# A change to a kernel

A Trainium2 kernel in Tile. Each change is traced through the code before it is run; then its result is given, and at the end why.

## The reference

~~~python
import math
import jax, jax.numpy as jnp
from jax import lax
import numpy as np
D_MODEL = 1024
BATCH = 1
SEQ = 2048
DEPTH = 1
MEM_LEN = 256
ATT_WIDTH = D_MODEL // 2
HEAD_DIM = 64
N_ATT_HEADS = ATT_WIDTH // HEAD_DIM
CONV_WIDTH = D_MODEL - ATT_WIDTH
CONV_K = 3
DILATED_PATTERNS = ((128, 1), (512, 4), (2048, 16))
N_MEM_HEADS = 4
MEM_HEAD_DIM = D_MODEL // N_MEM_HEADS
D_FF = 4 * D_MODEL
NORM_EPS = 1e-6
NEG_INF = -1e30
IN_COLS = 3 * ATT_WIDTH + 3 * CONV_WIDTH
kernel_name = "hybrid_dilated_attn_shortconv_block"
def rms_norm(x, g):
    xf = x.astype(jnp.float32)
    y = xf * lax.rsqrt(jnp.mean(xf * xf, axis=-1, keepdims=True) + NORM_EPS)
    return (y * g.astype(jnp.float32)).astype(x.dtype)
def dilated_window_attention(q, k, v, window, dilation):
    b, s, h, e = q.shape
    steps = window // dilation
    span = steps * dilation
    s_pad = -(-s // span) * span
    nb = s_pad // span
    pad = ((0, 0), (0, s_pad - s), (0, 0), (0, 0))
    def blocks(t):
        return jnp.pad(t, pad).reshape(b, nb, steps, dilation, h, e)
    def with_prev(t):
        prev = jnp.pad(t, ((0, 0), (1, 0), (0, 0), (0, 0), (0, 0), (0, 0)))[:, :-1]
        return jnp.concatenate([prev, t], axis=2)
    qb = blocks(q)
    kk = with_prev(blocks(k))
    vv = with_prev(blocks(v))
    scale = 1.0 / math.sqrt(e)
    scores = jnp.einsum('bnqrhe,bnkrhe->bnrhqk', qb, kk).astype(jnp.float32) * scale
    i = jnp.arange(steps)[:, None]
    j = jnp.arange(2 * steps)[None, :]
    band = (j >= i) & (j <= i + steps)
    has_prev = (jnp.arange(nb) > 0)[:, None, None]
    valid = band[None] & (has_prev | (j[None] >= steps))
    scores = jnp.where(valid[None, :, None, None], scores, NEG_INF)
    lse = jax.nn.logsumexp(scores, axis=-1)
    p = jnp.exp(scores - lse[..., None]).astype(v.dtype)
    o = jnp.einsum('bnrhqk,bnkrhe->bnqrhe', p, vv)
    o = o.reshape(b, s_pad, h, e)[:, :s]
    lse = jnp.transpose(lse, (0, 1, 4, 2, 3)).reshape(b, s_pad, h)[:, :s]
    return o, lse
def short_gated_conv(bg, cg, xc, conv_w):
    u = cg * xc
    up = jnp.pad(u, ((0, 0), (CONV_K - 1, 0), (0, 0)))
    s = u.shape[1]
    conv = sum(up[:, tap:tap + s] * conv_w[tap] for tap in range(CONV_K))
    return bg * conv
def hybrid_mixer(h, w_in, conv_w, g_attn_out, g_conv_out, w_out):
    b, s, _ = h.shape
    proj = h @ w_in
    q, k, v, bg, cg, xc = jnp.split(proj, 6, axis=-1)
    q = q.reshape(b, s, N_ATT_HEADS, HEAD_DIM)
    k = k.reshape(b, s, N_ATT_HEADS, HEAD_DIM)
    v = v.reshape(b, s, N_ATT_HEADS, HEAD_DIM)
    outs, lses = [], []
    for window, dilation in DILATED_PATTERNS:
        o, lse = dilated_window_attention(q, k, v, window, dilation)
        outs.append(o)
        lses.append(lse)
    mix_w = jax.nn.softmax(jnp.stack(lses, axis=0), axis=0)
    attn = jnp.einsum('pbsh,pbshe->bshe', mix_w, jnp.stack(outs, axis=0).astype(jnp.float32))
    attn = attn.astype(h.dtype).reshape(b, s, ATT_WIDTH)
    conv = short_gated_conv(bg, cg, xc, conv_w)
    merged = jnp.concatenate([rms_norm(attn, g_attn_out), rms_norm(conv, g_conv_out)], axis=-1)
    return merged @ w_out
def memory_cross_attention(h, mem_n, w_q_mem, w_kv_mem, w_o_mem):
    b, s, _ = h.shape
    q = (h @ w_q_mem).reshape(b, s, N_MEM_HEADS, MEM_HEAD_DIM)
    kv = mem_n @ w_kv_mem
    k, v = jnp.split(kv, 2, axis=-1)
    k = k.reshape(b, MEM_LEN, N_MEM_HEADS, MEM_HEAD_DIM)
    v = v.reshape(b, MEM_LEN, N_MEM_HEADS, MEM_HEAD_DIM)
    scores = jnp.einsum('bshe,bmhe->bhsm', q, k).astype(jnp.float32) / math.sqrt(MEM_HEAD_DIM)
    p = jax.nn.softmax(scores, axis=-1).astype(v.dtype)
    o = jnp.einsum('bhsm,bmhe->bshe', p, v).reshape(b, s, D_MODEL)
    return o @ w_o_mem
def squared_relu_mlp(h, w_up, w_down):
    a = jax.nn.relu(h @ w_up)
    return (a * a) @ w_down
def setup_inputs(seed: int = 0) -> dict:
    key = jax.random.key(seed)
    ks = jax.random.split(key, 17)
    f32 = jnp.float32
    def dense(k, fan_in, shape, gain=1.0):
        return jax.random.normal(k, shape, f32) * (gain * fan_in ** -0.5)
    def gain(k, n):
        return 1.0 + 0.02 * jax.random.normal(k, (n,), f32)
    return {
        "x": jax.random.normal(ks[0], (BATCH, SEQ, D_MODEL), f32),
        "mem": jax.random.normal(ks[1], (BATCH, MEM_LEN, D_MODEL), f32),
        "g_mix": gain(ks[2], D_MODEL),
        "w_in": dense(ks[3], D_MODEL, (D_MODEL, IN_COLS)),
        "conv_w": dense(ks[4], CONV_K, (CONV_K, CONV_WIDTH)),
        "g_attn_out": gain(ks[5], ATT_WIDTH),
        "g_conv_out": gain(ks[6], CONV_WIDTH),
        "w_out": dense(ks[7], D_MODEL, (D_MODEL, D_MODEL), 0.5),
        "g_xattn": gain(ks[8], D_MODEL),
        "g_mem": gain(ks[9], D_MODEL),
        "w_q_mem": dense(ks[10], D_MODEL, (D_MODEL, D_MODEL)),
        "w_kv_mem": dense(ks[11], D_MODEL, (D_MODEL, 2 * D_MODEL)),
        "w_o_mem": dense(ks[12], D_MODEL, (D_MODEL, D_MODEL), 0.5),
        "g_mlp": gain(ks[13], D_MODEL),
        "w_up": dense(ks[14], D_MODEL, (D_MODEL, D_FF)),
        "w_down": dense(ks[15], D_FF, (D_FF, D_MODEL), 0.5),
        "g_final": gain(ks[16], D_MODEL),
    }
def reference(x, mem, g_mix, w_in, conv_w, g_attn_out, g_conv_out, w_out,
              g_xattn, g_mem, w_q_mem, w_kv_mem, w_o_mem,
              g_mlp, w_up, w_down, g_final):
    for _ in range(DEPTH):
        x = x + hybrid_mixer(rms_norm(x, g_mix), w_in, conv_w, g_attn_out, g_conv_out, w_out)
        x = x + memory_cross_attention(rms_norm(x, g_xattn), rms_norm(mem, g_mem),
                                       w_q_mem, w_kv_mem, w_o_mem)
        x = x + squared_relu_mlp(rms_norm(x, g_mlp), w_up, w_down)
    return rms_norm(x, g_final)
_drawn_inputs = setup_inputs
def setup_inputs(seed=0):
    import zlib
    import numpy as np
    out = dict(_drawn_inputs(seed))
    spreads = {}
    factors = {'g_mix': 3.424,
     'g_attn_out': 8.0,
     'g_conv_out': 8.0,
     'g_xattn': 8.0,
     'g_mem': 8.0,
     'g_mlp': 4.941,
     'g_final': 2.866}
    for name, (base, spread) in spreads.items():
        noise = np.random.default_rng([zlib.crc32(name.encode()), seed]).standard_normal(out[name].shape)
        drawn = base * np.exp(spread * noise) if base else spread * noise
        out[name] = __import__('jax').numpy.asarray(drawn.astype(out[name].dtype))
    for name, factor in factors.items():
        out[name] = (out[name] * factor).astype(out[name].dtype)
    return out
~~~

## The kernel

This version passes the check below. Parts that the changes do not touch are left out, as marked.

~~~python
import concourse.bass as bass
from concourse import mybir
F32 = mybir.dt.float32
F32R = mybir.dt.float32r
AF = mybir.ActivationFunctionType
OP = mybir.AluOpType
AX = mybir.AxisListType
PSUM = bass.MemoryType.PSUM
T, D, FF, J = 2048, 1024, 4096, 256
KC = D // 128
NTB = T // 512
HT = 1024
EPS = 1e-6
NEG = -1e30
NPAGE, NW, NS = 20, 6, 10
def f(ap):
    return ap.bitcast(F32)
class Later:
    def __init__(self):
        self.t, self.n, self.todo = 0, 0, []
    def at(self, d, fn, *args):
        self.todo.append((self.t + d, self.n, fn, args))
        self.n += 1
    def tick(self):
        self.t += 1
        due = sorted(x for x in self.todo if x[0] <= self.t)
        self.todo = [x for x in self.todo if x[0] > self.t]
        for _, _, fn, args in due:
            fn(*args)
    def flush(self):
        while self.todo:
            self.tick()
def body(tc, a, out):
    with tc.manual_schedule():
        _body(tc, a, out)
def _body(tc, a, out):
    nc = tc.nc
    pe, dve, act, pool, sp = nc.tensor, nc.vector, nc.scalar, nc.gpsimd, nc.sync
    cp = tc.alloc_tile_pool(name="const", bufs=1)
    dp = tc.alloc_tile_pool(name="dram", bufs=1, space=bass.MemoryType.DRAM)
    mp = tc.alloc_tile_pool(name="main", bufs=1)
    pp = tc.alloc_tile_pool(name="psum", bufs=1, space=PSUM)
    lt = Later()
    later, tick = lt.at, lt.tick
    def page(shape, dt=F32):
        return mp.tile(shape, dt, name="pg", tag="pg", bufs=NPAGE)
    def w4(shape, dt=F32):
        return mp.tile(shape, dt, name="w4", tag="w4", bufs=NW)
    def s2(shape, dt=F32):
        return mp.tile(shape, dt, name="s2", tag="s2", bufs=NS)
    def bank(shape=(128, 512)):
        return pp.tile(list(shape), F32, name="ps", tag="ps", bufs=8)
    def const(name, shape):
        t = cp.tile(shape, F32, name=name)
        sp.dma_start(t, a[name])
        return t
    vd = dp.tile([3, T, 512], F32, name="vd")
    qkd = dp.tile([4, 4, 128, T], F32, name="qkd")
    bgd = dp.tile([NTB, 128, 4, 512], F32, name="bgd")
    ud = dp.tile([2, 128, 4, 512], F32, name="ud")
    cvd = dp.tile([4, 128, T], F32, name="cvd")
    atd = dp.tile([4, 128, T], F32, name="atd")
    x1d = dp.tile([KC, 128, T], F32, name="x1d")
    aqd = dp.tile([2, 2, 128, 4, 512], F32, name="aqd")
    wbd = dp.tile([2, 2, 128, 4, 512], F32, name="wbd")
    ptd = dp.tile([2, 2, 2, 128, 4, 512], F32, name="ptd")
    x2d = dp.tile([KC, 128, T], F32, name="x2d")
    memd = dp.tile([128, KC, J], F32, name="memd")
    mzd = dp.tile([4, 2, 3, 2, T], F32, name="mzd")
    btd = dp.tile([4, 3, 2, T], F32, name="btd")
    def split(hi, lo, src, eng=None):
        act.activation(hi, src, AF.Copy)
        (eng or dve).tensor_tensor(lo, src, f(hi), OP.subtract)
    def mm3(ps, items):
        n = len(items)
        for i, (wh, wl, xh, xl) in enumerate(items):
            pe.matmul(ps, wh, xh, start=i == 0, stop=False)
            pe.matmul(ps, wh, xl, start=False, stop=False)
            pe.matmul(ps, wl, xh, start=False, stop=i == n - 1)
    def rsqrt(dst, src, n, width):
        tmp = cp.tile([128, 32], F32, name="tmp", bufs=2)
        ms, s, r, t = (tmp[:, i * n:(i + 1) * n] for i in range(4))
        dve.tensor_scalar(ms, src, 1.0 / width, EPS, OP.mult, OP.add)
        act.activation(s, ms, AF.Sqrt)
        dve.reciprocal(r, s)
        dve.tensor_tensor(t, r, r, OP.mult)
        dve.tensor_tensor(t, t, ms, OP.mult)
        dve.tensor_scalar(t, t, -0.5, 1.5, OP.mult, OP.add)
        dve.tensor_tensor(dst, r, t, OP.mult)
    def rows(acc):
        st = bank()
        n = acc.shape[1] // 128
        for j in range(n):
            pe.matmul(st[:, j:j + 1], acc[:, j * 128:j * 128 + 128], ones, start=True, stop=True)
        return st[:, :n]
    def bcast(r):
        rb = bank()
        n = r.shape[1]
        for j in range(n):
            pe.transpose(rb[:, j * 128:j * 128 + 128], r[:, j:j + 1].to_broadcast([128, 128]), ident)
        return rb[:, :n * 128]
    def rvec():
        return cp.tile([128, 8], F32, name="rvec", bufs=4)
    def addsq(acc, c, eng=None):
        if acc is None:
            acc = s2([128, c.shape[1]])
            act.activation(acc, c, AF.Square)
            return acc
        sq = s2([128, c.shape[1]])
        act.activation(sq, c, AF.Square)
        (eng or pool).tensor_tensor(acc, acc, sq, OP.add)
        return acc
    class Weights:
        def __init__(self, srcs, deep):
            self.srcs, self.deep, self.raw, self.hl = srcs, deep, {}, {}
        def load(self, i):
            if i >= len(self.srcs) or i in self.raw:
                return
            i -= i % 2
            t = page([128, 2, KC, 128])
            for j in range(2):
                self.raw[i + j] = t[:, j]
                sp.dma_start(t[:, j], self.srcs[i + j].rearrange("p (k c) -> p k c", k=KC))
        def split(self, i):
            if i < len(self.srcs) and i not in self.hl:
                self.load(i)
                self.hl[i] = w4([128, KC, 128], F32R), w4([128, KC, 128], F32R)
                for j, e in enumerate((dve if i else pool, pool)):
                    split(*(t_[:, 4 * j:4 * j + 4] for t_ in (*self.hl[i], self.raw[i])), e)
        def get(self, i):
            for d in range(2 + self.deep):
                self.split(i + d)
            for d in range(2, 5):
                self.load(i + d)
            return self.hl[i]
    order = (1, 2, 6, 7, 4, 5, 3)
    QUAD = [(0, 0), (0, 1), (1, 0), (1, 1)]
    DST = {1: (0, 0), 2: (0, 0), 6: (0, 1), 7: (1, 1), 4: (1, 0), 5: (1, 1), 3: (0, 1)}
    DONE = (2, 4, 5, 3)
    KIND = ["ux", "qk"] * 2 + [None] * 2 + ["w", "w", "s", "s", "o", "o"] + ["up", "down"] * 8
    NS_ = len(KIND)
    KEEP = [kd in ("ux", "qk", "up") for kd in KIND]
    BQ = [{} for g in range(NS_)]
    WQ, WP, OP_, S2_, TS, C = {}, {}, {}, {}, {}, {}
    LOOK = 4
    bk, pss, OUT = {}, {}, {}
    WSUM = ({3: (-2, -1, 4, 5), 2: (-2, -1, 4, 5), 1: (14, 15, 16, 17), 4: (18, 19, 20, 21)},
            {3: (-2, -1, 2, 4), 2: (-2, 0, 3, 5), 1: (10, 13, 14, 17), 4: (18, 19, 20, 21)})
    OSUM = ({3: (0, 1, 2, 3), 2: (0, 1, 2, 3), 4: (6, 7, 8, 9), 1: (10, 11, 12, 13)},
# ... lines 150 to 165 left out
    def w_hi(n):
        g, r = divmod(n, 28)
        p, m = order[r // 4], r % 4
        src = S2_[m] if p in (6, 3) else WQ[g, *{1: (0, 0), 2: (0, 1), 7: (0, 0), 4: (1, 1), 5: (1, 0)}[p]][:, m]
        WP[n] = t_ = w4([128, 2, 4, 128], F32R)
        hi, lo = (t_[:, l].rearrange("p k c -> p (k c)") for l in range(2))
        act.activation(hi, src, AF.Copy)
        WP["lo", n] = lo, src, hi
    def w_lo(n, eng):
        lo, src, hi = WP.pop(("lo", n))
        eng.tensor_tensor(lo, src, f(hi), OP.subtract)
    def w_sum(g, i, m):
        a11, a12, a21, a22 = (WQ[g, i_, j][:, m] for i_, j in QUAD)
        if i == 3:
            dve.tensor_tensor(a11, a11, a21, OP.subtract)
        if i == 2:
            S2_[m] = s2([128, 512])
            dve.tensor_tensor(S2_[m], a22, a11, OP.subtract)
        if i == 1:
            dve.tensor_tensor(a21, a21, a22, OP.add)
        if i == 4:
            dve.tensor_tensor(S2_[m], a12, S2_[m], OP.subtract)
    def o_sum(g, i, k):
        b11, b12, b21, b22 = (BQ[g][q][:, k] for q in QUAD)
        if KEEP[g]:
            x, y, op = {3: (b12, b11, OP.subtract), 4: (b21, b12, OP.subtract), 1: (b22, b12, OP.subtract)}[i]
            to = TS[g, i, k] = s2([128, 512])
        else:
            x, y, op, to = {3: (b22, b12, OP.subtract, b12), 2: (b11, b12, OP.add, b11),
                            4: (b21, b11, OP.subtract, b21), 1: (b22, b11, OP.subtract, b11)}[i]
        dve.tensor_tensor(to, x, y, op)
# ... lines 197 to 210 left out
    def o_lo(o, k, eng):
        lo, src, hi = OP_.pop(("lo", o, k))
        eng.tensor_tensor(lo, src, f(hi), OP.subtract)
    plan, post = {}, {}
    def put(n, *job):
        plan.setdefault(n, []).append(job)
    def after(n, *job):
        post.setdefault(n, []).append(job)
    def w_eng(n):
        g = n // 28
        return dve if n % 4 == 1 and (KIND[g] in ("ux", "up", "down") and g != 19 or g == 10) else pool
    steps = [n for n in range(NS_ * 28) if KIND[n // 28]]
    W0 = 6 * 28
    for n in steps:
        put(W0 + (-2, -1, 0, 0)[n - W0] if W0 <= n < W0 + 4 else n - LOOK, w_hi, n)
        if n % 4 == 0:
            for k in range(4):
                put(n - 4 + k // 2, o_hi, n // 4, k)
    for n in steps:
        put(W0 + (-1, 0, 0, 1)[n - W0] if W0 <= n < W0 + 4 else n - LOOK + 1, w_lo, n, w_eng(n))
        if n % 4 == 0:
            for k in range(4):
                put(n - 3 + k // 2, o_lo, n // 4, k, dve)
    for g in range(NS_):
        if KIND[g]:
            for fn, tab in ((w_sum, WSUM[KEEP[g]]), (o_sum, OSUM[KEEP[g]])):
                for i, ds in tab.items():
                    for m, d in enumerate(ds):
                        if g == 6 and i in (2, 3):
                            d = (1, 2, 4, 5)[m] if fn is w_sum else (3, 3, 4, 4)[m]
                        put(28 * g + d, fn, g, i, m)
        if KIND[g] and g + 1 < NS_ and KIND[g + 1]:
            for d, q in ((13, (0, 0)), (19, (1, 1)), (21, (1, 0)), (22, (0, 1))):
                after(28 * g + d, w_load, g + 1, *q)
    def ahead(n):
        for fn, *args in plan.pop(n, ()):
            fn(*args)
    def behind(n):
        for fn, *args in post.pop(n, ()):
            fn(*args)
    def done(n):
        g, r = divmod(n, 28)
        OUT[KIND[g]](g, order[r // 4], r % 4, pss.pop(n))
    def step(n, prev=True):
        if prev:
            done(n - 1)
        ahead(n)
        pss[n] = mlp_mm(n)
        behind(n)
        tick()
    def mlp_mm(n, cols=slice(0, 512), mid=None):
        r = n % 28
        p, m = order[r // 4], r % 4
        if cols.start == 0:
            if p in (1, 2, 5):
                bk[p, m] = bank()
        ps = bk[{6: 1, 7: 1, 4: 1, 3: 5}.get(p, p), m][:, cols]
        wt, o = WP[n], OP_[n // 4]
        for k in range(4):
            for j, (l, x) in enumerate(((0, 0), (0, 1), (1, 0))):
                pe.matmul(ps, wt[:, l, k], o[x][:, k, cols], start=k == 0 and j == 0 and p in (1, 2, 5),
                          stop=k == 3 and j == 2, skip_group_check=True)
            if mid and k == 1:
                mid()
        return ps
    def half(hf, j):
        return slice(hf * HT + j * 512, hf * HT + j * 512 + 512)
    acc_ = {}
    def square(key, y, eng):
        sq = s2([128, 512])
        act.activation(sq, y, AF.Square)
        if key not in acc_:
            acc_[key] = sq
        else:
            later(1, eng.tensor_tensor, acc_[key], acc_[key], sq, OP.add)
    def dma(dst, src):
        sp.dma_start(dst, src)
    xt, XU, XH = {}, {}, [{}, {}]
    BQ[0] = BQ[1] = XH[0]
    BQ[2] = BQ[3] = XH[1]
    rx, rbx, accx = {}, {}, {}
    def ld_x(n):
        if n < 8:
            xt[n] = [w4([128, 4, 256]) for _ in range(2)]
            if n:
                for i in range(2):
                    sp.dma_start(xt[n][i], a["xT"][:, 4 * i:4 * i + 4, n * 256:n * 256 + 256])
    ld_x(0)
    wvr = [page([128, 4, 512]) for i in range(2)]
    g_mix = cp.tile([128, KC], F32, name="g_mix")
    for i in range(4):
        js = slice(2 * i % 4, 2 * i % 4 + 2)
        sp.dma_start(xt[0][i // 2][:, js], a["xT"][:, 2 * i:2 * i + 2, :256])
        if i == 0:
            sp.dma_start(g_mix, a["g_mix"])
        sp.dma_start(wvr[i // 2][:, js], a["w_v"][:, 2 * i:2 * i + 2])
    ones = cp.tile([128, 1], F32, name="ones")
    dve.memset(ones, 1.0)
    dummy = cp.tile([128, 1], F32, name="dummy")
    act.activation(dummy, ones, AF.Sqrt)
    ld_x(1)
    ident = const("ident", [128, 128])
    wbr = [page([128, 2, KC, 128]) for i in range(2)]
    for i in range(4):
        sp.dma_start(wbr[i // 2][:, i % 2], a["w_in"][16 + i].rearrange("p (k c) -> p k c", k=KC))
    ld_x(2)
    g_ac = const("g_ac", [128, KC])
    g_x = const("g_xattn", [128, KC])
    g_mem = const("g_mem", [128, KC])
    g_mlp = const("g_mlp", [128, KC])
    g_fin = const("g_final", [128, KC])
    cw = const("conv_w", [128, 4, 3])
    r1 = cp.tile([128, 16], F32, name="r1")
    r1s = cp.tile([128, 16], F32, name="r1s")
    ss2 = cp.tile([128, 16], F32, name="ss2")
    rc = cp.tile([128, 16], F32, name="rc")
    wv = [[page([128, 4, 512], F32R) for l in range(2)] for i in range(2)]
    wb = []
    def xk(n, k):
        return xt[n][k // 4][:, k % 4]
    def stat_sq(n, i):
        sq = s2([128, 2, 256])
        act.activation(sq, xt[n][i // 2][:, 2 * (i % 2):2 * (i % 2) + 2], AF.Square)
        accx[n, i] = sq
        if i:
            dve.tensor_tensor(accx[n, 0], accx[n, 0], sq, OP.add)
        if i == 3:
            accx[n] = accx[n, 0][:, 0]
            dve.tensor_tensor(accx[n], accx[n], accx[n, 0][:, 1], OP.add)
    def stat_mm(n):
        st = rows(accx[n])
        rx[n] = cp.tile([128, 2], F32, name="rx", bufs=4)
        rsqrt(rx[n], st, 2, D)
    def stat_rb(n):
        rbx[n] = s2([128, 256])
        act.activation(rbx[n], bcast(rx[n]), AF.Copy)
    def raw_split(n, k):
        if k == 0:
            XU[n] = [page([128, KC, 256], F32R) for l in range(2)]
        hi, lo = (XU[n][l][:, k] for l in range(2))
        g = g_mix[:, k:k + 1]
        act.activation(hi, xk(n, k), AF.Copy, scale=g)
        dve.scalar_tensor_tensor(lo, xk(n, k), g, f(hi), op0=OP.mult, op1=OP.subtract)
    def scale_k(n, k):
        q = k // 4, n // 2 % 2
        if q not in XH[n // 4]:
            XH[n // 4][q] = page([128, 4, 512])
        dve.scalar_tensor_tensor(XH[n // 4][q][:, k % 4, n % 2 * 256:n % 2 * 256 + 256], xk(n, k), g_mix[:, k:k + 1], rbx[n],
                                 op0=OP.mult, op1=OP.mult)
    def raw_v(n, k, pss):
        wh, wl = (wv[k // 4][l][:, k % 4] for l in range(2))
        for j in range(2):
            xh, xl = (XU[n][l][:, k, j * 128:j * 128 + 128] for l in range(2))
            for i, (st_, mv) in enumerate(((xh, wh), (xh, wl), (xl, wh))):
                pe.matmul(pss[j], st_, mv, start=k == 0 and i == 0, stop=k == KC - 1 and i == 2)
    def store_v(b, vs):
        a_, rr = divmod(b, 4)
        sp.dma_start(vd[2, b * 128:b * 128 + 128, :], vs)
        sp.dma_start(vd[1].rearrange("(n rr a u) c -> rr a n u c", n=4, rr=4, a=4)[rr, a_], vs)
        sp.dma_start(vd[0].rearrange("(n r u) c -> r n u c", n=16, r=16)[b], vs)
    def v_outs(n, pss):
        for j in range(2):
            vs = s2([128, 512])
            act.activation(vs, pss[j], AF.Copy, scale=rx[n][:, j:j + 1])
            later(1, store_v, 2 * n + j, vs)
    def gate(n, m, fn=None):
        if m % 2 == 0:
            bk["g"] = bank()
        ps = bk["g"][:, m % 2 * 256:m % 2 * 256 + 256]
        mm3(ps, [(wb[m][:, 0, k], wb[m][:, 1, k], XU[n][0][:, k], XU[n][1][:, k]) for k in range(KC)])
        if m % 2:
            to = s2([128, 2, 256])
            for i in range(2):
                dve.tensor_tensor(to[:, i], bk["g"][:, i * 256:i * 256 + 256], rbx[n], OP.mult)
            later(1, dma, bgd[n // 2, :, m - 1:m + 1, n % 2 * 256:n % 2 * 256 + 256], to)
        tick()
    def h_sum(hf, k):
        b11, b12, b21, b22 = (XH[hf][q][:, k] for q in QUAD)
        dve.tensor_tensor(b12, b22, b12, OP.subtract)
        dve.tensor_tensor(b12, b11, b12, OP.add)
    def ahead_x(n):
        if n < 8:
            for k in range(KC):
                raw_split(n, k)
                if k % 2:
                    stat_sq(n, k // 2)
    def finish_x(n):
        for k in range(KC):
            scale_k(n, k)
        ld_x(n + 3)
    pss0 = [[bank(), bank()] for i in range(2)]
    for k in range(KC):
        raw_split(0, k)
        split(wv[k // 4][0][:, k % 4], wv[k // 4][1][:, k % 4], wvr[k // 4][:, k % 4], pool)
        raw_v(0, k, pss0[0])
        if k % 2:
            stat_sq(0, k // 2)
    ahead_x(1)
    for k in range(KC):
        if k % 2 == 0:
            t_ = page([128, 2, KC, 128], F32R)
            wb.append(t_)
            split(t_[:, 0], t_[:, 1], wbr[k // 4][:, k // 2 % 2], pool)
        raw_v(1, k, pss0[1])
        if k == 1:
            stat_mm(0)
        if k == 4:
            stat_rb(0)
            v_outs(0, pss0[0])
            stat_mm(1)
    finish_x(0)
    stat_rb(1)
    tick()
    for m in range(4):
        gate(0, m)
        if m == 0:
            v_outs(1, pss0[1])
            finish_x(1)
    ahead_x(2)
    for m in range(4):
        gate(1, m)
    for n in range(2, 8):
        ps = [bank(), bank()]
        for k in range(KC):
            raw_v(n, k, ps)
            if k == 1:
                stat_mm(n)
            if k == 4:
                stat_rb(n)
        v_outs(n, ps)
        if n == 7:
            w_load(0, 0, 0)
            w_load(0, 1, 0)
            w_load(0, 1, 1)
            w_load(0, 0, 1)
        finish_x(n)
        tick()
        for m in range(4):
            if n == 7:
                ahead(m - 4)
            gate(n, m)
            if m == 0:
                ahead_x(n + 1)
        if n == 4:
            for k in range(4):
                later(1 + k, h_sum, 0, k)
    U, BG, CY = {}, {}, {}
    def ux_out(g, p, m, ps):
        hf = g // 2
        i, j = DST[p]
        if i == 0 or j:
            if (g, i, j) not in C:
                C[g, i, j] = page([128, 4, 512])
            c = C[g, i, j][:, m]
        if p in (1, 6, 7):
            act.activation(c, ps, AF.Copy)
        elif p == 4:
            c = C[g, 0, 0][:, m]
            dve.tensor_tensor(c, ps, c, OP.mult)
        else:
            dve.tensor_tensor(c, ps, c, OP.add)
            if p == 3:
                dve.tensor_tensor(c, c, C[g, 1, 1][:, m], OP.mult)
        if p in (4, 3) and m == 3:
            U[hf, j] = C[g, 0, j]
            if hf == 0:
                later(1, dma, ud[j], U[hf, j])
    def qk_split(g, i, j, m, src):
        if m % 2 == 0:
            bk["k"] = page([128, 2, 2, 512], F32R)
        t_ = bk["k"][:, m % 2]
        act.activation(t_[:, 0], src, AF.Copy)
        later(1, dve.tensor_tensor, t_[:, 1], src, f(t_[:, 0]), OP.subtract)
        for l in range(2):
            later(1 + l, dma, qkd[m, 2 * i + l, :, half(g // 2, j)], f(t_[:, l]))
    def qk_out(g, p, m, ps):
        i, j = DST[p]
        if p == 4:
            qk_split(g, i, j, m, ps)
            return
        if (g, i, j) not in C:
            C[g, i, j] = page([128, 4, 512])
        c = C[g, i, j][:, m]
        if p in (1, 6, 7):
# ... lines 495 to 499 left out
    def u_load(j):
        U[0, j] = page([128, 4, 512])
        sp.dma_start(U[0, j], ud[j])
    def bg_load(hf, j):
        BG[hf, j] = page([128, 4, 512])
        sp.dma_start(BG[hf, j], bgd[2 * hf + j])
    def u_edge():
        U["e"] = [None] * 4
        for c in range(4):
            if c % 2 == 0:
                t_ = s2([128, 2, 2, 128])
                dve.memset(t_[:, :, :, 0:1], 0.0)
            dve.tensor_copy(t_[:, c % 2, :, 1:128], U[1, 1][:, c].rearrange("p (r u) -> p r u", u=128)[:, 2:4, 0:127])
            U["e"][c] = t_[:, c % 2].rearrange("p r u -> p (r u)")
    def conv(hf, j, c):
        tb = 2 * hf + j
# ... lines 516 to 518 left out
        before = U[(tb - 1) // 2, (tb - 1) % 2][:, c] if tb else U["e"][c]
        act.activation(y, u, AF.Copy, scale=cw[:, c, 2:3])
        for i in (1, 0):
            later(2 - i, conv_tap, y, u, before[:, before.shape[1] - 256 + 128 * i:], cw[:, c, i:i + 1])
        later(2, (pool if hf == j else dve).tensor_tensor, y, y, BG[hf, j][:, c], OP.mult)
        later(3, square, ("c", tb), y, pool)
        if c == 3:
            later(3, dma, cvd[:, :, half(hf, j)].rearrange("c p t -> p c t"), CY[tb])
            later(6, conv_rows, tb)
    def conv_tap(y, u, before, w):
        n = before.shape[1]
        dve.scalar_tensor_tensor(y[:, n:], u[:, :512 - n], w, y[:, n:], op0=OP.mult, op1=OP.add)
        dve.scalar_tensor_tensor(y[:, :n], before, w, y[:, :n], op0=OP.mult, op1=OP.add)
    def conv_rows(tb):
        rsqrt(rc[:, tb * 4:tb * 4 + 4], rows(acc_["c", tb]), 4, 512)
# ... lines 534 to 543 left out
    def mem_load(src):
        mem["x"] = page([128, KC, J])
        sp.dma_start(mem["x"], src)
    def mk(k):
        return mem["x"][:, k]
    def mem_sum(k):
        mem["acc"] = addsq(mem.get("acc"), mk(k), dve)
    def mem_rows():
        st = rows(mem["acc"])
        mem["r"] = rvec()
        rsqrt(mem["r"][:, :2], st, 2, D)
    def mem_scale(k):
        if k == 0:
            mem["rb"] = bcast(mem["r"][:, :2])
        dve.scalar_tensor_tensor(mk(k), mk(k), g_mem[:, k:k + 1], mem["rb"], op0=OP.mult, op1=OP.mult)
        if k == 7:
            later(2, dma, memd, mem["x"])
    def mem_pages():
        mem["hl"] = [page([128, KC, J], F32R) for l in range(2)]
    def mem_split(k):
        split(mem["hl"][0][:, k], mem["hl"][1][:, k], mk(k), pool)
    WS2 = Weights([a["w_kv"][i] for i in range(8)] + [a["w_qT"][i] for i in range(8)], True)
    for n, fn, *args in ((32, mem_load, a["memT"]), (40, mem_rows), (94, mem_load, memd), (98, mem_pages),
                         (98, WS2.load, 0), (106, WS2.load, 2), (109, WS2.load, 4), (108, WS2.split, 0), (110, WS2.split, 1)):
        after(n, fn, *args)
    for k in range(KC):
# ... lines 570 to 575 left out
    K, QT, VT = {}, {}, {}
    def load_q(pr):
        for h in range(2):
            QT[pr, 2, h] = t_ = page([128, T], F32R)
            for l in range(2):
                sp.dma_start(f(t_[l * 64:l * 64 + 64]), qkd[pr, l, h * 64:h * 64 + 64])
    def order_q(pr, pat, b):
# ... lines 583 to 586 left out
        if pat:
            to = to.rearrange("p (n rr a u) -> p a rr n u", n=4, rr=4, a=4)[:, b]
            pool.tensor_copy(to, src.rearrange("p (rr n u) -> p rr n u", rr=4, n=4))
        else:
            to = to.rearrange("p (n b r u) -> p b r n u", n=16, b=4, r=4)[:, b]
# ... lines 592 to 596 left out
    def load_k(pr, h, i):
        K[pr, h, i] = t_ = page([128, T], F32R)
        src = qkd[pr, 2 + i, h * 64:h * 64 + 64]
        sp.dma_start(f(t_[0:64]), src)
        if pr:
            sp.dma_start(f(t_[64:128]), src)
    def dup_k(h, i):
        dve.tensor_copy(K[0, h, i][64:128], f(K[0, h, i][0:64]))
    def load_v(pr, pat):
        VT[pr, pat] = t_ = page([128, 16, 128])
        sp.dma_start(t_, vd[pat].rearrange("(b q) c -> q b c", q=128)[:, :, pr * 128:pr * 128 + 128])
# ... lines 608 to 612 left out
    QO = (0, 2, 4, 6, 8, 9, 11, 13)
    def halves(t_, pat):
        if pat == 1:
            return t_.rearrange("p (a h u) -> p h a u", a=4, h=2)
        return t_.rearrange("p (r h u) -> p h r u", r=16, h=2)
    def first(pat, b):
        return pat == 2 or (pat == 1 and b < 4) or (pat == 0 and b == 0)
    def qk(i):
        pr, pat, b = units[i]
        if pat == 2 and b == 0:
            stat[pr] = cp.tile([128, 2, 96], F32, name="stat", bufs=2)
# ... lines 624 to 634 left out
        S = bank()
        Sm = s2([128, 512])
        P = s2([128, 512])
# ... lines 638 to 640 left out
        for h in range(2):
# ... lines 642 to 650 left out
            else:
                n0 = max(b - 1, 0) * 8
                kv = [t_.rearrange("p (r u) -> p r u", r=16)[:, :, n0:n0 + 16] for t_ in kt]
            pe.matmul(Sh, qv, kv[0], start=True, stop=False)
            pe.matmul(Sh, qv, kv[1], start=False, stop=True)
        for h in range(2):
            Sh = S[:, h * 256:h * 256 + 256]
# ... lines 658 to 678 left out
    def kblocks(i):
        pr, pat, b = units[i]
        if first(pat, b):
            return [(0, b)]
        return [(0, b - 4 if pat == 1 else b - 1), (1, b)]
    def tr(i):
        kbs = kblocks(i)
        pt = bank()
        t_ = s2([128, 2, 2, 128])
        for j, (half, _) in enumerate(kbs):
            for h in range(2):
                pe.transpose(pt[:, j * 256 + h * 128:j * 256 + h * 128 + 128],
                             PR[i][:, h * 256 + half * 128:h * 256 + half * 128 + 128], ident)
        w = 256 * len(kbs)
        dve.tensor_copy(t_.rearrange("p i h q -> p (i h q)")[:, :w], pt[:, :w])
        PTT[i] = t_
    def pv(i):
        pr, pat, b = units[i]
# ... lines 697 to 701 left out
        nps = NPS[0]
        V = VT[pr, pat]
        for j, (_, kb) in enumerate(kbs):
            for h in range(2):
                pe.matmul(nps[h * 64:h * 64 + 64, b % 4], V[:, kb, h * 64:h * 64 + 64], PTT[i][:, j, h],
                          start=j == 0, stop=j == len(kbs) - 1, skip_group_check=True)
        if b % 4 == 3:
            g = b // 4
            Np = NT[pr, pat]
            if pat == 2:
                act.activation(Np[:, g * 512:g * 512 + 512], nps.rearrange("p b q -> p (b q)"), AF.Copy)
            elif pat == 1:
                dst = Np.rearrange("p (a rr u) -> p rr a u", a=4, rr=4)[:, :, :, g * 32:g * 32 + 32]
                act.activation(dst, nps.rearrange("p rr (a u) -> p rr a u", a=4), AF.Copy)
            else:
                dst = Np.rearrange("p (r n u) -> p n r u", r=16, n=16)[:, g * 4:g * 4 + 4]
                act.activation(dst, nps.rearrange("p n (r u) -> p n r u", r=16), AF.Copy)
    cb = {}
    def comb_t(pr):
        cb["s"] = ts_ = w4([128, 2, 128])
        for i in range(2):
            tp = bank()[:96, :128]
            pe.transpose(tp, stat[pr][:, i], ident)
            dve.tensor_copy(ts_[:96, i], tp)
    def comb_st(pr):
        ts_ = cb["s"]
        for i in range(2):
            d = mzd[pr, i]
            for h in range(2):
                sp.dma_start(d[0, h].rearrange("(r b u) -> b r u", r=16, b=16), ts_[h * 16:h * 16 + 16, i])
                sp.dma_start(d[1, h].rearrange("(a b u) -> b a u", a=4, b=16), ts_[32 + h * 16:48 + h * 16, i])
            sp.dma_start(d[2].rearrange("h (b q) -> (h b) q", b=16), ts_[64:96, i])
    def comb_ld(pr):
        cb["w"] = w4([128, 14, 32])
        for i in range(2):
            sp.dma_start(cb["w"][:, i * 3:i * 3 + 3],
                         mzd[pr, i].rearrange("p h t -> p (h t)").rearrange("p (g c) -> g p c", c=32))
    def comb_w(pr, part, eng):
        w = cb["w"]
        M, e, ez = w[:, 12], w[:, 6:9], w[:, 9:12]
        if part == 0:
            dve.tensor_tensor(M, w[:, 0], w[:, 1], OP.min)
            dve.tensor_tensor(M, M, w[:, 2], OP.min)
            for i in range(3):
                eng.tensor_tensor(e[:, i], M, w[:, i], OP.subtract)
        if part == 1:
            act.activation(e, e, AF.Exp)
            eng.tensor_tensor(ez, e, w[:, 3:6], OP.mult)
            eng.tensor_tensor(M, ez[:, 0], ez[:, 1], OP.add)
            eng.tensor_tensor(M, M, ez[:, 2], OP.add)
        if part == 2:
            dve.reciprocal(M, M)
            for i in range(3):
                eng.tensor_tensor(e[:, i], e[:, i], M, OP.mult)
    def comb_bt(pr):
        sp.dma_start(btd[pr].rearrange("p h t -> p (h t)").rearrange("p (g c) -> g p c", c=32), cb["w"][:, 6:9])
    def comb_tb(pr, tb, eng, bts):
        ts = slice(tb * 512, tb * 512 + 512)
        N = [NT[pr, i] for i in range(3)]
        n = 0
        for i in range(3):
            for x, y, op in ((N[i], bts[i], OP.mult), (N[0], N[i][:, ts], OP.add))[:2 if i else 1]:
                x = x[:, ts]
                if pr == 3:
                    later(n if tb else n // 2, eng.tensor_tensor, x, x, y, op)
                else:
                    eng.tensor_tensor(x, x, y, op)
                n += 1
    def comb_ldb(pr, tb, eng, d1, d2):
        ts = slice(tb * 512, tb * 512 + 512)
        b01 = w4([128, 2, 512])
        b2 = (s2 if pr == 3 else w4)([128, 512])
        bts = [b01[:, 0], b01[:, 1], b2]
        for h in range(2):
            hs = slice(h * 64, h * 64 + 64)
            sp.dma_start(b01[hs], btd[pr, 0:2, h, ts].unsqueeze(0).to_broadcast([64, 2, 512]))
            sp.dma_start(b2[hs], btd[pr, 2, h:h + 1, ts].to_broadcast([64, 512]))
        later(d1, comb_tb, pr, tb, eng, bts)
        if pr < 3 or tb > 1:
            later(d2, dma, atd[pr, :, ts], NT[pr, 0][:, ts])
    def combine(pr):
        last = pr == 3
        eng = dve if last else pool
        for d, fn in zip((1, 1, 4) if last else (1, 2, 4), (comb_t, comb_st, comb_ld)):
            later(d, fn, pr)
        for i in range(3):
            later((4, 5, 5)[i] if last else 8 + 2 * i, comb_w, pr, i, eng)
        later(6 if last else 14, comb_bt, pr)
        for tb in range(NTB):
            if last:
                later((6, 7, 10, 14)[tb], comb_ldb, pr, tb, dve if tb < 2 else pool, 3, 10)
            else:
                later(15 + 5 * tb, comb_ldb, pr, tb, pool, 2, 8)
    yb = {}
    def y_load(i, tb):
        yb[i, tb] = d = {"y": page([128, 4, 512])}
        n = 4 if i or tb > 1 else 3
        ts = slice(tb * 512, tb * 512 + 512)
        sp.dma_start(d["y"][:, :n], (atd, cvd)[i][:n, :, ts].rearrange("k p t -> p k t"))
        d["k"] = [d["y"][:, k] for k in range(n)]
        if n == 3:
            d["k"].append(NT[3, 0][:, ts])
        if i:
            d["r"] = rc[:, tb * 4:tb * 4 + 4]
    def y_sum(i, tb):
        d = yb[i, tb]
        acc = None
        for k in range(4):
            acc = addsq(acc, d["k"][k], dve)
        d["acc"] = acc
    def y_rows(i, tb):
        d = yb[i, tb]
        st = rows(d["acc"])
        d["r"] = rvec()[:, :4]
        rsqrt(d["r"], st, 4, 512)
    def y_rb(i, tb):
        d = yb[i, tb]
        d["rb"] = bcast(d["r"])
    def y_k(i, tb, k):
        d = yb[i, tb]
        dve.scalar_tensor_tensor(d["y"][:, k], d["k"][k], g_ac[:, 4 * i + k:4 * i + k + 1], d["rb"],
                                 op0=OP.mult, op1=OP.mult)
    def y_scale(i, tb, t0, step=0):
        later(t0, y_rb, i, tb)
        for k in range(4):
            later(t0 + step * k, y_k, i, tb, k)
    A = {}
    K5 = [page([128, KC, J], F32R) for l in range(2)]
    def fold_q(t):
        h, e = divmod(t, 2)
        if e == 0:
            bk["f"] = [bank() for i in range(4)]
        if h % 2 == 0 and e == 1:
            for i in range(2):
                A[i, h // 2] = page([128, 4, 512])
        wh, wl = WS2.get(8 + t)
        kh, kl = K5[0][:, t], K5[1][:, t]
        for fc in range(KC):
            ps = bk["f"][fc // 2][:, fc % 2 * J:fc % 2 * J + J]
            for j, (st_, mv) in enumerate(((wh, kh), (wh, kl), (wl, kh))):
                pe.matmul(ps, st_[:, fc], mv, start=e == 0 and j == 0 and fc % 2 == 0, stop=e == 1 and j == 2,
                          skip_group_check=True)
            if e and fc % 2:
                for i in range(2):
                    fk = fc - 1 + i
                    to = A[fk // 4, h // 2][:, fk % 4, h % 2 * J:h % 2 * J + J]
                    src, g = bk["f"][fc // 2][:, i * J:i * J + J], g_x[:, fk:fk + 1]
                    if fc % 4 == 1:
                        act.activation(to, src, AF.Copy, scale=g)
                    else:
                        dve.tensor_scalar(to, src, g, None, OP.mult)
        if e and h % 2:
            for i in range(2):
                later(1 if h == 1 else 14 + 4 * i, dma, aqd[i, h // 2], A[i, h // 2])
    def mem_proj(t, w, KV, eng):
        ps = bank()[:, :J]
        mm3(ps, [(w[0][:, k], w[1][:, k], mem["hl"][0][:, k], mem["hl"][1][:, k]) for k in range(KC)])
        split(KV[0][:, t], KV[1][:, t], ps, eng)
    for j in range(16):
        if j < 8:
            mem_proj(j, WS2.get(j), K5, dve)
        else:
            if j == 15:
                act.activation(dummy, ones, AF.Exp)
                qk(0)
                qk(1)
            fold_q(j - 8)
        behind(4 * 28 + j)
        if j == 4:
            load_q(0)
        if j == 10:
            load_v(0, 2)
        if j in (6, 7, 8, 9):
            load_k(0, (j - 6) // 2, (j - 6) % 2)
        if j in (10, 11, 12, 13):
            dup_k((j - 10) // 2, (j - 10) % 2)
        tick()
    WS = Weights([a["w_kv"][i] for i in range(8, 16)] + [a["w_o"][i] for i in range(8)], True)
    for i in range(len(units) + 4):
        if i % 2 == 0:
            for fn, d in ((qk, 0), (tr, 2), (pv, 4)):
                for u in (i - d, i - d + 1):
                    if (2 if fn is qk else 0) <= u < len(units):
                        fn(u)
                        if fn is pv and units[u][1:] == (0, 15):
                            combine(units[u][0])
        if i == 192 - 38:
            later(18, WS.load, 0)
            later(20, mem_load, memd)
            later(22, WS.load, 2)
            later(24, y_load, 1, 0)
            later(26, y_load, 1, 1)
            later(30, mem_pages)
            for k in range(KC):
                later(31 + k // 2, mem_split, k)
            later(36, WS.split, 0)
            later(41, w_load, 6, 0, 0)
            later(42, w_load, 6, 0, 1)
            later(42, WS.load, 4)
            later(43, WS.load, 6)
        tick()
    R = {}
    def r_load(g, i, j):
        R[g, i, j] = page([128, 4, 512])
        ts = half(g % 2, j)
        sp.dma_start(R[g, i, j], a["xT"][:, 4 * i:4 * i + 4, ts] if g < 8 else
                     x1d[4 * i:4 * i + 4, :, ts].rearrange("k p t -> p k t"))
    def x1_rows(tb, acc):
        st = rows(acc)
        rsqrt(r1[:, tb * 4:tb * 4 + 4], st, 4, D)
        dve.tensor_scalar(r1s[:, tb * 4:tb * 4 + 4], r1[:, tb * 4:tb * 4 + 4], -1.0 / 16, None, OP.mult)
        dve.tensor_scalar(r1[:, tb * 4:tb * 4 + 4], r1[:, tb * 4:tb * 4 + 4], 1.0 / 16, None, OP.mult)
    def x2_rows(tb, acc):
        st = rows(acc)
        dve.tensor_copy(ss2[:, tb * 4:tb * 4 + 4], st)
    def res_out(g, p, m, ps):
        t = g % 2
        i, j = DST[p]
        y = R[g, i, j][:, m]
        dve.tensor_tensor(y, ps, y, OP.add)
        if p in DONE:
            square((g, j), y, pool)
            if m == 3:
                later(1, dma, (x1d if g < 8 else x2d)[4 * i:4 * i + 4, :, half(t, j)].rearrange("k p t -> p k t"), R[g, i, j])
            if (p, m) in ((4, 3), (3, 3)):
                later(2, x1_rows if g < 8 else x2_rows, 2 * t + j, acc_[g, j])
    PT = {}
    def b_load(g, i, j):
        BQ[g][i, j] = page([128, 4, 512])
        sp.dma_start(BQ[g][i, j], aqd[i, j] if g < 10 else ptd[g - 10, i, j])
    def soft_out(g, p, m, ps):
        i, j = DST[p]
        if (g, i, j) not in C:
            C[g, i, j] = page([128, 4, 512])
        P = C[g, i, j][:, m]
        if p in (1, 6, 7):
            act.activation(P, ps, AF.Copy)
            return
        c = g % 2 * 8 + i * 4 + m
        sm = cp.tile([128, 8], F32, name="small", bufs=6)
        P2, ps2 = (t_.rearrange("p (h j) -> p h j", h=2) for t_ in (P, ps))
        if p == 4:
            dve.tensor_reduce(sm[:, 0:2], ps2, op=OP.max, axis=AX.X)
        else:
            for h in range(2):
                dve.tensor_tensor_reduce(P2[:, h], ps2[:, h], P2[:, h], 1.0, -3e38, OP.add, OP.max, sm[:, h:h + 1])
        dve.tensor_scalar(sm[:, 2:4], sm[:, 0:2], r1s[:, c:c + 1], None, OP.mult)
        for h in range(2):
            act.activation(P2[:, h], (ps2 if p == 4 else P2)[:, h], AF.Exp, bias=sm[:, 2 + h:3 + h], scale=r1[:, c:c + 1],
                           accum_out=sm[:, 4 + h:5 + h])
        later(1, soft_norm, P2, sm)
        later(2, soft_t, g, i, j, m, P)
    def soft_norm(P2, sm):
        dve.reciprocal(sm[:, 6:8], sm[:, 4:6])
        for h in range(2):
            dve.tensor_scalar(P2[:, h], P2[:, h], sm[:, 6 + h:7 + h], None, OP.mult)
    def soft_t(g, i, j, m, P):
        pt = bank((128, 4, 128))
        for k in range(4):
            pe.transpose(pt[:, k], P[:, k * 128:k * 128 + 128], ident)
        if m == 0:
            PT[g, j, i] = page([128, 4, 512])
        act.activation(PT[g, j, i][:, :, m * 128:m * 128 + 128], pt, AF.Copy)
        if m == 3:
            later(1, dma, ptd[g - 8, j, i], PT[g, j, i])
    X, Y = [{}, {}], {}
    ssr = {}
    FIN = 14
    def x_load(hf, i, j):
        X[hf][i, j] = page([128, 4, 512])
        sp.dma_start(X[hf][i, j], x2d[4 * i:4 * i + 4, :, half(hf, j)].rearrange("k p t -> p k t"))
    def x_rs(hf):
        ssr[hf] = rvec()
        rsqrt(ssr[hf], ss2[:, hf * 8:hf * 8 + 8], 8, D)
    def x_rb(hf, j):
        ssr["rb", hf, j] = bcast(ssr[hf][:, j * 4:j * 4 + 4])
    def x_scale(hf, j, k):
        x = X[hf][k // 4, j][:, k % 4]
        dve.scalar_tensor_tensor(x, x, g_mlp[:, k:k + 1], ssr["rb", hf, j], op0=OP.mult, op1=OP.mult)
    def x_sum(hf, k):
        b11, b12, b21, b22 = (X[hf][i, j][:, k] for i, j in QUAD)
        dve.tensor_tensor(b12, b22, b12, OP.subtract)
        dve.tensor_tensor(b12, b11, b12, OP.add)
    def y_in(hf, i, j):
        Y[hf, i, j] = page([128, 4, 512])
        sp.dma_start(Y[hf, i, j], x2d[4 * i:4 * i + 4, :, half(hf, j)].rearrange("k p t -> p k t"))
# ... lines 988 to 1001 left out
    def fin_rows(hf, j):
        st = rows(acc_["y", hf, j])
        ssr["f", hf, j] = rvec()
        rsqrt(ssr["f", hf, j][:, :4], st, 4, D)
    def fin_rb(hf, j):
        ssr["fb", hf, j] = bcast(ssr["f", hf, j][:, :4])
    def fin_m(hf, j, k):
        y = Y[hf, k // 4, j][:, k % 4]
        dve.scalar_tensor_tensor(y, y, g_fin[:, k:k + 1], ssr["fb", hf, j], op0=OP.mult, op1=OP.mult)
        if k % 4 == 3:
            sp.dma_start(out[k - 3:k + 1, :, half(hf, j)].rearrange("k p t -> p k t"), Y[hf, k // 4, j])
    def final(hf, j):
        later(1, fin_rows, hf, j)
        d = 2 if hf else FIN
        later(d, fin_rb, hf, j)
        for k in range(KC):
            later(d + 1 + (k // 2 if hf else k), fin_m, hf, j, k)
    def down_out(g, p, m, ps):
        q, hf = (g - 12) // 2 % 4, (g - 12) // 8
        i, j = DST[p]
        y = Y[hf, i, j][:, m]
        dve.tensor_tensor(y, ps, y, OP.add)
        if q == 3 and p in DONE:
            square(("y", hf, j), y, dve if hf and j and p == 3 else pool)
            if (p, m) in ((4, 3), (3, 3)):
                later(1, final, hf, j)
            if hf == 1 and j == 1:
                act.activation(y, y, AF.Copy, scale=g_fin[:, 4 * i + m:4 * i + m + 1])
# ... lines 1030 to 1033 left out
    def y_put(i, tb):
        BQ[6 + tb // 2][1 - i, tb % 2] = yb[i, tb]["y"]
    for i, tb, d in ((1, 2, 8), (1, 3, 10), (0, 2, 12), (0, 3, 13)):
# ... lines 1037 to 1048 left out
    XLD = {(0, 0): 4, (1, 0): 6, (1, 1): 12, (0, 1): 13}
    XSC = {(0, 0): (9, 11, 13, 15), (1, 0): (20, 21, 22, 23), (1, 1): (21, 22, 23, 24), (0, 1): (27, 28, 29, 30)}
# ... lines 1051 to 1067 left out
    B = {}
    V5 = [page([128, KC, J], F32R) for l in range(2)]
    def fold_o(t):
# ... lines 1071 to 1078 left out
        for jb in range(2):
            jl = slice(jb * 128, jb * 128 + 128)
            for nh in range(2):
                ns = slice(nh * 4, nh * 4 + 4)
                ps = bk["f"][jb][nh]
                for j, (st_, mv) in enumerate(((vh, wh), (vh, wl), (vl, wh))):
# ... lines 1085 to 1127 left out
    def last_mm(h, mid=None):
        cs = slice(h * 256, h * 256 + 256)
        y = Y[1, 0, 1][:, 3, cs]
        dve.tensor_tensor(y, mlp_mm(n, cs, mid), y, OP.add)
        act.activation(sq[h], y, AF.Square)
    def last_rows(h):
        st = bk["st"]
        for j in range(2):
            c = 2 * h + j
            pe.matmul(st[:, c:c + 1], acc_["y", 1, 1][:, c * 128:c * 128 + 128], ones, start=True, stop=False)
            pe.matmul(st[:, c:c + 1], sq[h][:, j * 128:j * 128 + 128], ones, start=False, stop=True)
        rsqrt(rv[h][:, :2], st[:, 2 * h:2 * h + 2], 2, D)
    def last_rb(h):
        rbp[h] = bcast(rv[h][:, :2])
        act.activation(rbs[h], rbp[h], AF.Copy)
    def last_out(h, *work):
        cs = slice(h * 256, h * 256 + 256)
        hs = slice(HT + 512 + h * 256, HT + 768 + h * 256)
        for (i, j), eng in work:
            for m in (2 * j, 2 * j + 1):
                y = Y[1, i, 1][:, m, cs]
                if (i, m) == (0, 3):
                    dve.scalar_tensor_tensor(y, y, g_fin[:, 3:4], rbp[h], op0=OP.mult, op1=OP.mult)
                else:
                    eng.tensor_tensor(y, y, rbs[h] if eng is pool else rbp[h], OP.mult)
            k = 4 * i + 2 * j
            sp.dma_start(out[k:k + 2, :, hs].rearrange("k p t -> p k t"), Y[1, i, 1][:, 2 * j:2 * j + 2, cs])
    last_mm(0)
    last_mm(1, lambda: last_rows(0))
    last_rb(0)
    last_out(0, ((0, 0), dve), ((1, 0), pool))
    last_rows(1)
    last_rb(1)
    last_out(0, ((0, 1), dve), ((1, 1), pool))
    last_out(1, ((0, 0), dve), ((1, 1), pool), ((0, 1), dve), ((1, 0), dve))
    lt.flush()
    pp.release()
# ... lines 1165 to 1167 left out
def _layouts(inp):
# ... lines 1169 to 1173 left out
    def feat(m):
        return np.ascontiguousarray(m.reshape(-1, 128, m.shape[1]).transpose(1, 0, 2))
    def mtiles(w):
        k, m = w.shape
        return np.ascontiguousarray(w.reshape(k // 128, 128, m // 128, 128).transpose(2, 1, 0, 3)
                                    .reshape(m // 128, 128, k))
    def col(g):
        return np.ascontiguousarray(g.reshape(-1, 128).T)
    o["xT"] = feat(n["x"][0].T[:, perm])
    o["memT"] = feat(n["mem"][0].T)
    w = n["w_in"]
    t = mtiles(w)
    o["w_in"] = np.ascontiguousarray(t[[*range(16, 24), *range(8), *range(12, 16)]])
    o["w_v"] = feat(w[:, 1024:1536])
    o["w_out"] = mtiles(n["w_out"])
    o["w_kv"] = mtiles(n["w_kv_mem"])
# ... lines 1190 to 1194 left out
    o["g_ac"] = col(np.concatenate([n["g_attn_out"], n["g_conv_out"]]))
    for g in ("g_mix", "g_xattn", "g_mem", "g_mlp", "g_final"):
        o[g] = col(n[g])
    o["ident"] = np.eye(128, dtype=np.float32)
    def mask(qi, ki, kb, cur):
        ok = ((kb == cur - 1) & (ki >= qi)) | ((kb == cur) & (ki <= qi))
        return np.where(ok, np.float32(0), np.float32(NEG)).astype(np.float32)
# ... lines 1202 to 1214 left out
def kernel(**inputs):
# ... lines 1216 to 1219 left out
    arrays, perm = _layouts(inputs)
    nc = bacc.Bacc("TRN2", target_bir_lowering=False, num_devices=1)
    aps = {n: nc.dram_tensor(n, v.shape, mybir.dt.from_np(v.dtype), kind="ExternalInput").ap()
           for n, v in arrays.items()}
    out = nc.dram_tensor("out_0_dram", (KC, 128, T), F32, kind="ExternalOutput").ap()
# ... lines 1225 to 1232 left out
~~~

## The check

Each version is built for the chip and then run in the instruction-level simulator with its race detector on. The run must end, and the outputs must be finite and agree with the reference within bounds. A version can fail by a data race, a semaphore race, a deadlock, NaN or inf, wrong values, a read of memory that it has not written, or a refusal by the build. The simulator fills memory that was never written with NaN and refuses most reads of bytes that still belong to an earlier tile. Tile gives a tile its slot at its first write; tiles of one tag take their slots in the order in which the code first writes them, while other ready work may be reordered; a deadlock over slots is found when the kernel is built.

## Change 1, to the kernel above

~~~diff
--- before.py
+++ after.py
@@ -789,7 +789,7 @@
         later(6 if last else 14, comb_bt, pr)
         for tb in range(NTB):
             if last:
-                later((6, 7, 10, 14)[tb], comb_ldb, pr, tb, dve if tb < 2 else pool, 3, 10)
+                later((5, 7, 10, 14)[tb], comb_ldb, pr, tb, dve if tb < 2 else pool, 3, 10)
             else:
                 later(15 + 5 * tb, comb_ldb, pr, tb, pool, 2, 8)
     yb = {}
@@ -885,7 +885,7 @@
                         fn(u)
                         if fn is pv and units[u][1:] == (0, 15):
                             combine(units[u][0])
-        if i == 192 - 38:
+        if i == 192 - 40:
             later(18, WS.load, 0)
             later(20, mem_load, memd)
             later(22, WS.load, 2)
~~~

### Trace

1. The hunks.
- Hunk 1, in `combine`, `last` branch: `comb_ldb(3, 0)` moves from delay 6 to delay 5. It touches DRAM `btd[3]`, tags `w4` and `s2`, and `NT[3, *]` columns 0:512.
- Hunk 2: the block guarded by `i == 192 - 38` (154) is now guarded by `i == 152`. Every prefetch in it runs two ticks earlier, touching tags `pg` and `w4`.

2. The time of `combine(3)`. `pv` handles units `i-4` and `i-3`, so unit 191, (3, 0, 15), comes at i = 194. Call the counter there t. `Later.at` stores `self.t + d`. `tick` adds one, then runs jobs with time <= t, sorted by time and then by number. Delay 5 therefore runs one whole tick before delay 6.

3. The list for pr = 3.
- t+1: `comb_t`, `comb_st`.
- t+4: `comb_ld`, `comb_w` part 0.
- t+5: `comb_w` parts 1 and 2, now followed by `comb_ldb(3, 0)`, which is registered after them.
- t+6: `comb_bt(3)`, since `later(6 if last else 14, comb_bt, pr)` is unchanged.
- t+7, t+10 and t+14: `comb_ldb` for tb 1, 2 and 3.

Before the change, `comb_bt` and `comb_ldb(3, 0)` shared t+6, and `comb_bt` had the lower number, so it came first.

4. Who writes `btd[3]` before the moved read? `comb_ldb` issues `sp.dma_start(b01[hs], btd[pr, 0:2, h, ts]...)` and `sp.dma_start(b2[hs], btd[pr, 2, h:h + 1, ts]...)`. With pr = 3, tb = 0 these read `btd[3, 0:3, h, 0:512]`. The only printed writer is `comb_bt`: `sp.dma_start(btd[pr]..., cb["w"][:, 6:9])`. Calls for pr = 0, 1 and 2 fill `btd[0]` to `btd[2]`, which are different leading indices. `btd` has shape [4, 3, 2, T], so nothing aliases index 3. `comb_bt(3)` is traced one tick after the read.

5. Could the dependency tracker repair this? It draws edges in traced order. The read precedes the write, so the edge makes the write wait for the read. That leaves no race, but the read fetches the old contents. `btd` already has writes to other indices; this region alone is unfilled. The simulator holds NaN there.

6. Where the NaN goes. `comb_tb` at +3 executes `eng.tensor_tensor(x, x, y, op)` with `N[i][:, 0:512]` and `bts[i]`. Multiplying by NaN gives NaN, and the adds put it in `NT[3, 0][:, 0:512]`. For i = 0, tb = 0, `y_load` uses `NT[3, 0][:, ts]` as its fourth chunk, and `y_sum` squares it into the norm. Columns 0:512 become NaN and feed the output projection. Tb 1 to 3 still load after `comb_bt` and are sound.

7. `w4` in hunk 1: does `b01` now overlap `cb["w"]`? It does: `comb_bt` reads `cb["w"]` at t+6, while `b01` is first written at t+5. One more of the six `w4` slots is needed for that tick. The surrounding step loop and `w_load` are left out, so the total cannot be formed; no deadlock is shown.

8. Pages in hunk 2, with 20 slots. `WS.load(0)` moves from the end of i = 171 to the end of 169, `mem_load` from 173 to 171, `WS.load(2)` from 175 to 173, and the two `y_load` calls from 177 and 179 to 175 and 177. Around the end of 175 the printed users are K 4, ordered Q for pattern 0 2, V 2, NT of pr 3 up to 3, NT of pr 2 up to 3, and four prefetches: 18. The next `y_load` makes 19. The lifetime of the raw Q pages depends on `order_q`, which is partly left out. The margin is thin, yet no excess follows from the printed lines.

9. Data of the early prefetches. `memd` was written after tick 94 of the MLP part, long before i = 171. `cvd` for tb 0 and 1 comes from `conv`, in the same earlier part. `mem_split` still starts after `mem_pages`, because both keep their relative delays. These reads find their writers.

10. Weighing. The read of `btd[3]` ahead of its only writer happens on every schedule. Slot exhaustion is merely possible and rests on unseen lines. The unwritten bytes are NaN by the simulator's fill and pass straight into arithmetic. The forecast is a failure showing as NaN; the same defect might instead be reported as a read of unwritten memory.

Verdict before the run: it produces NaN or inf (chance of passing: 3 in 100).

### Result

The version produced NaN or inf.

~~~text
NonfiniteError: btd_81 has 65536 nan elements, 100%
~~~

## Trying a fix

Step 4 found it. The message's `btd_81` is `btd`, and 65536 = 64 × 2 × 512 elements is one `b01` load from `btd[pr, 0:2, h, ts]`, wholly unwritten. The repair must register `comb_bt(3)` ahead of `comb_ldb(3, 0)` in the same tick, keeping the earlier load.

~~~diff
--- before.py
+++ after.py
@@ -787,5 +787,5 @@
         for i in range(3):
             later((4, 5, 5)[i] if last else 8 + 2 * i, comb_w, pr, i, eng)
-        later(6 if last else 14, comb_bt, pr)
+        later(5 if last else 14, comb_bt, pr)
         for tb in range(NTB):
             if last:
~~~

At t+5 the registration numbers now give `comb_w` parts 1 and 2, `comb_bt`, then `comb_ldb(3, 0)`, so the weights are computed, stored and loaded in that order. The last read of `cb["w"]` also precedes the first write of `b01`, which eases `w4`. The failing version already passed the slot check at build, so the earlier prefetches are a small risk. A later fault hidden by the NaN remains possible, but the printed readers have their writers. Chance of passing: 92 in 100.

The patched version passed the check.

The run confirms that storing `btd[3]` before `comb_ldb(3, 0)` cures the fault, with both hunks in force. The patch adds only the order that the data needs and gives up no part of the change. No run tested hunk 2 alone, and the patched version was not run on a chip. The loads for tb 1 to 3 were already traced after the store.

## Why change 1 failed

The deciding rules are the code's trace order by `Later` and the check's rule that unwritten memory holds NaN. Tile follows the traced order, so it makes a later write wait for an earlier read and cannot supply the data. Before the change the two jobs shared t+6, and the lower registration number of `comb_bt(3)` protected the load.

A chip would be harmed too: the load would fetch whatever DRAM held, and those weights multiply `NT[3, i]`.

The trace in hindsight. The forecast was right. Steps 3 to 5 decided it. Step 6 follows the NaN on into `NT`, but the message stops at the `btd` data itself. Step 6 is also wrong that `comb_tb` executes the arithmetic at +3: for pr = 3 it only queues each operation, by `later(n if tb else n // 2, eng.tensor_tensor, x, x, y, op)`, so they run in later ticks. The forecast does not depend on this.

Step 9 is false in "`memd` was written after tick 94": entry `(94, mem_load, memd)` reads `memd` back, and the write is `later(2, dma, memd, mem["x"])` in `mem_scale`, which must come earlier.

Step 8 rested on the partly unseen `order_q`, and step 9's `cvd` on partly unseen `conv`. The patched version keeps the `i == 192 - 40` guard, so the page doubt is settled for the check. Step 7's `w4` overlap is absent from the patched version's traced order, because `comb_bt(3)` now precedes the load at t+5. The failing version was itself built and reached the simulator, and a deadlock over slots is found at the build, so that overlap caused none.

To carry over. When the delay of a job that reads a tile is lowered in a deferred-job queue, or the delay of the job that writes those bytes is raised, compare the ticks in which the two jobs run, breaking ties by registration number; dependency tracking preserves the traced order and will not put the write first.
